# A change to a kernel

A Trainium2 kernel in raw Bass. Each change is traced through the code before it is run; then its result is given, and at the end why.

## The inputs

From the reference program:

~~~python
D_MODEL = 1024
BATCH = 1
SEQ = 512
DEPTH = 1
CTX_LEN = 256
GRID_W = 64
NORM_EPS = 1e-6
RW_HEAD = 64
RW_HEADS = D_MODEL // RW_HEAD
RW_DIM = RW_HEADS * RW_HEAD
RW_DECAY_LORA = 64
RW_AAA_LORA = 64
RW_GATE_LORA = 128
RW_GN_EPS = 64e-5
RW_COLS = 3 * RW_DIM + 2 * RW_DECAY_LORA + 2 * RW_AAA_LORA + RW_GATE_LORA
RW_SPLITS = (RW_DIM, 2 * RW_DIM, 3 * RW_DIM, 3 * RW_DIM + 2 * RW_DECAY_LORA, 3 * RW_DIM + 2 * RW_DECAY_LORA + 2 * RW_AAA_LORA)
SSM_DIM = 2 * D_MODEL
SSM_HEAD = 64
SSM_HEADS = SSM_DIM // SSM_HEAD
SSM_GROUPS = 4
SSM_HPG = SSM_HEADS // SSM_GROUPS
SSM_STATE = 128
SSM_CONV = 5
SSM_CHUNK = 128
SSM_BC = SSM_GROUPS * SSM_STATE
SSM_CONV_DIM = SSM_DIM + 2 * SSM_BC
SSM_COLS = SSM_DIM + SSM_CONV_DIM + 2 * SSM_HEADS
GATE_COLS = 2 * D_MODEL
N_IN = RW_COLS + SSM_COLS + GATE_COLS
IN_SPLITS = (RW_COLS, RW_COLS + SSM_COLS)
N_EXPERTS = 16
EXPERT_FF = 1024
EC_CAPACITY = 2
F32 = jnp.float32
DEPTH_2 = 2
N_MIXERS = 2
N_HGRN_LAYERS = DEPTH_2 // 2
def setup_inputs(seed=0):
    out = dict(first_inputs(seed))
    for name, value in second_inputs(seed + 1).items():
        if name != "x":
            out[name + "_2"] = value
    return out
def setup_inputs(seed=0):
    import zlib
    import numpy as np
    out = dict(_drawn_inputs(seed))
    spreads = {}
    factors = {'norm2_post': 8.0,
     'rw_w2': 3.039,
     'rw_a0': 3.124,
     'rw_ln_w': 6.165,
     'rw_ln_b': 5.531,
     'ssm_conv_b': 2.825,
     'ssm_d': 4.442,
     'ssm_norm': 4.393,
     'ctx_2': 3.279,
     'norm1_g_2': 4.995,
     'norm2_g_2': 2.816,
     'attn_q_gain_2': 8.0,
     'attn_k_gain_2': 8.0,
     'attn_sink_2': 8.0,
     'hgrn_o_gain_2': 8.0,
     'hgrn_lb_logits_2': 6.599,
     'ffn_conv_b_2': 8.0}
    for name, (base, spread) in spreads.items():
        noise = np.random.default_rng([zlib.crc32(name.encode()), seed]).standard_normal(out[name].shape)
        drawn = base * np.exp(spread * noise) if base else spread * noise
        out[name] = jnp.asarray(drawn.astype(out[name].dtype))
    for name, factor in factors.items():
        out[name] = (out[name] * factor).astype(out[name].dtype)
    return out
~~~

## The kernel

This version passes the check below. Parts that the changes do not touch are left out, as marked.

~~~python
from contextlib import ExitStack
import numpy as np
import concourse.bass as bass
from concourse import mybir
F32 = mybir.dt.float32
F32R = mybir.dt.float32r
ALU = mybir.AluOpType
ACT = mybir.ActivationFunctionType
AX = mybir.AxisListType.X
P = 128
BANK = 512
class Stage(ExitStack):
# ... lines 13 to 15 left out
    def sem(self, name):
        self.sems.append(self.nc.alloc_semaphore(name))
        return self.sems[-1]
# ... lines 19 to 26 left out
D = 1024
LAT, CTX = 512, 256
# ... lines 29 to 34 left out
def rwkv(nc, pt, loras, params, edges, consts, ya):
# ... lines 36 to 40 left out
    with Stage(nc) as ctx:
        def sb(n, shape, dt=F32):
            return ctx.enter_context(nc.sbuf_tensor(f"rw_{n}", shape, dt))
        def sem(n):
            return ctx.sem(f"rw_{n}")
# ... lines 46 to 49 left out
        par, col, edge = sb("par", [P, 2, 16]), sb("col", [P, 2, 8]), sb("edge", [P, 8])
        edge_col = sb("edge_col", [P, 4])
        lora_w = sb("lora_w", [P, 2, 3, P])
        ident, blockones, centre = sb("ident", [P, CH]), sb("blockones", [P, CH]), sb("centre", [P, CH])
# ... lines 54 to 57 left out
        work = sb("work", [P, 4, 2, 6, CH + 1])
# ... lines 59 to 71 left out
        big = ctx.enter_context(nc.psum_tensor("rw_big", [P, 8, BANK], F32))
# ... lines 73 to 82 left out
        def split(lv):
            w = 1 << lv
            blocks = [[2 * w, 64 // w]] if w < 64 else []
            return blocks + ([[1, w]] if w > 1 or not blocks else [])
# ... lines 87 to 116 left out
        with nc.Block() as block:
# ... lines 118 to 190 left out
            def _(dve):
# ... lines 192 to 303 left out
                def choose(out, data, lv, first):
                    mask = bass.AP(mask_x, lv * 192 + 64 * first, [[LEVELS * 192, P], [64, 2], [0, 4]] + packed(lv))
                    return dve.copy_predicated(out, mask, data)
# ... lines 307 to 453 left out
            def _(pe):
# ... lines 455 to 535 left out
                def in_halves(b, q, m, lv):
                    part = big[m[0]:m[1], b, q:q + 64]
                    return part if lv in (0, 6) else part.rearrange("p (x w) -> p x w", w=1 << lv)
                def left(i, n):
# ... lines 540 to 670 left out
def ssm(nc, pt, dt_bias, a_log, d_skip, params, consts, u_out):
    with Stage(nc) as ctx:
        def sb(n, shape, dt=F32):
            return ctx.enter_context(nc.sbuf_tensor(f"ss_{n}", shape, dt))
        def sem(n):
            return ctx.sem(f"ss_{n}")
        NG = 4
        ident, tri, ones, one = sb("ident", [P, CH]), sb("tri", [P, 2, CH]), sb("ones", [P, CH]), sb("one", [P, 1])
        ident_r, mask_r = sb("ident_r", [P, CH], F32R), sb("mask_r", [P, 2, 4, CH], F32R)
        bias, alog, skip = sb("bias", [64, 1]), sb("alog", [P, 64]), sb("skip", [P, 32])
        par = sb("par", [P, NG * 6, 8])
# ... lines 682 to 693 left out
        big = ctx.enter_context(nc.psum_tensor("ss_big", [P, 8, 512], F32))
# ... lines 695 to 702 left out
        S = {n: sem(n) for n in names}
# ... lines 704 to 720 left out
        with nc.Block() as block:
            @block.sync
            def _(sp):
                def load_group(g):
# ... lines 725 to 727 left out
                    for a, n, first in ((0, 4, g * 4 + XBC_T), (4, 1, g + XBC_T + 16), (5, 1, g + XBC_T + 20)):
                        sp.dma_start(nat[:, a:a + n, :], pt[first:first + n, :, 0:LAT].rearrange("a p t -> p a t")).then_inc(S["group_in"], 16)
                        sp.dma_start(raw[:, a:a + n, LAT + 4:LAT + 4 + CTX], pt[first:first + n, :, LAT:TOK].rearrange("a p t -> p a t")).then_inc(S["group_in"], 16)
# ... lines 731 to 733 left out
                for dst, src in ((bias[:], dt_bias), (alog[:], a_log), (ident[:], consts["ident"]), (tri[:], consts["tri"]), (ones[:], consts["ones"]),
                                 (skip[:], d_skip), (par[:].rearrange("p (g t) n -> p g t n", g=NG), params.rearrange("g p t n -> p g t n"))):
                    sp.dma_start(dst, src).then_inc(S["const_in"], 16)
# ... lines 737 to 841 left out
            def _(act):
# ... lines 843 to 867 left out
                def y_copy(g, k):
                    c = (2, 1, 3, 0)[k]
                    act.wait_ge(S["tmp_used"], 8 * g + 4 + k + 1)
                    act.copy(ys[:, c], big[:, c, :]).then_inc(S["ys_copied"], 1)
# ... lines 872 to 933 left out
            def _(pool):
                pool.wait_ge(S["kinds_done"], 2)
                for g in range(NG):
                    tok = lambda c: heads(xtok[:, g % 2, 512 * c:512 * c + 512])
                    pool.wait_ge(S["tr_copied"], TURNS * g + 6)
                    for s, (n, d) in enumerate(steps):
# ... lines 940 to 945 left out
                        if s < 4:
                            if 4 * g + s >= 2:
                                pool.wait_ge(S["skip_done"], 4 * g + s - 1)
                            pool.tensor_tensor(heads(xs[:, s % 2]), tok(s), skip[:, GH * g:GH * g + GH].unsqueeze(2).to_broadcast([P, GH, 64]), ALU.mult).then_inc(S["xs_done"], 1)
                        if s == 3:
                            pool.wait_ge(S["tr_copied"], TURNS * g + 7)
                        if n >= 2:
# ... lines 953 to 956 left out
                            for half in range(2):
                                b = 2 * m + half
                                pool.wait_ge(S["exp_done"], b + 1)
                                pool.tensor_tensor(seg[:, b % 4], seg[:, b % 4], cbt[:, g % 2, c].unsqueeze(1).to_broadcast([P, 4, CH]), ALU.mult).then_inc(S["g_done"], 1)
            @block.tensor
            def _(pe):
# ... lines 963 to 1009 left out
                for g in range(NG):
                    more = g + 1 < NG
                    pe.wait_ge(S["tr_copied"], TURNS * g + TURNS)
                    for s, (n, d) in enumerate(steps):
# ... lines 1014 to 1020 left out
                        if s in (2, 3):
                            if g and s == 2:
                                pe.wait_ge(S["out_done"], g)
                            for t in (2 * s - 4, 2 * s - 3):
                                pe.wait_ge(S["xs_done"], 4 * g + t + 1)
                                pe.matmul(big[:, t, :], ident[:], xs[:, t % 2], start=True, stop=False).then_inc(S["skip_done"], 1)
# ... lines 1027 to 1029 left out
                        if n >= 2:
# ... lines 1031 to 1039 left out
                            for half in range(2):
# ... lines 1041 to 1046 left out
                                if 2 * j + half + 2 < 16:
                                    cum_rows(g, 2 * j + half + 2)
                                if more and s >= 10:
                                    turn(g + 1, 3 * (s - 10) + 1 + half)
                            pe.wait_ge(S["tmp_done"], m + 1)
                            pe.matmul(big[:, c, :], ident[:], tmp[:, m % 2], start=False, stop=j >= 4).then_inc(S["tmp_used"], 1)
# ... lines 1053 to 1056 left out
                    for t in range(4):
                        for c in range(4):
                            last = pe.transpose(big[:, t, c * CH:(c + 1) * CH], ys[:, c, t * CH:(t + 1) * CH], ident[:])
                        last.then_inc(S["ty_ready"], 1)
KD = D // P
def silu_columns(nc, name, c_in, c_out):
    with Stage(nc) as ctx:
        n = c_in.shape[1]
        c = ctx.enter_context(nc.sbuf_tensor(f"{name}_c", [P, n], F32))
        s = ctx.enter_context(nc.sbuf_tensor(f"{name}_s", [P, n], F32))
# ... lines 1067 to 1071 left out
                sp.wait_ge(done, 2)
                sp.dma_start(c_out, c[:]).then_inc(moved, 16)
                sp.wait_ge(moved, 32)
            @block.scalar
            def _(act):
                act.wait_ge(moved, 16)
                act.activation(s[:], c[:], ACT.Sigmoid).then_inc(done, 1)
            @block.vector
            def _(dve):
                dve.wait_ge(done, 1)
                dve.tensor_tensor(c[:], c[:], s[:], ALU.mult).then_inc(done, 1)
# ... lines 1083 to 1113 stand in the diff
            "up_ready", "act_done", "hid_done", "turned_ready", "turned_done", "down_ready", "ye_done"))
        back_ready, back_done = sem("back_ready"), sem("back_done")
# ... lines 1116 to 1128 stand in the diff
                for e in range(N_EXP):
                    for kh in range(2):
                        if e:
                            sp.wait_ge(up_ready, 2 * e + kh - 1)
                        load(w13[kh][:, 0], w1, e, kh, w13_in[kh])
                        load(w13[kh][:, 1], w3, e, kh, w13_in[kh])
# ... lines 1135 to 1157 stand in the diff
                last.then_inc(S["rows_ready"], 1)
                pe.wait_ge(S["slots_done"], 1)
# ... lines 1160 to 1204 stand in the diff
                    pe.wait_ge(turned_done, e + 1)
                    if e >= 2:
                        pe.wait_ge(ye_done, 2 * (e - 1))
                    for kh in range(2):
                        pe.wait_ge(w2_in[kh], e * 32 + 32)
                        for k in range(KH):
                            for half in range(2):
                                last = pe.matmul(big[64 * half:64 * half + 64, 6 + par, :], hid_t[:, k, kh], w2s[kh][:, half, k],
# ... lines 1213 to 1235 stand in the diff
                    for half in range(2):
                        act.copy(ye[64 * par:64 * par + 64, pair % 2, half * 512:half * 512 + 512], big[64 * half:64 * half + 64, 6 + par, :]).then_inc(ye_done, 1)
# ... lines 1238 to 1243 stand in the diff
                dve.drain()
                dve.tensor_tensor(aff[:], logits, mx[:].unsqueeze(2).to_broadcast([P, 4, N_EXP]), ALU.subtract)
                dve.drain().then_inc(S["maxed"], 1)
                dve.wait_ge(S["exped"], 1)
                dve.tensor_reduce(mx[:], aff[:], AX, ALU.add)
                dve.drain()
                dve.reciprocal(mx[:], mx[:])
                dve.drain()
# ... lines 1252 to 1263 stand in the diff
                dve.tensor_tensor_scan(work[:, 2], ones[:], work[:, 1], 0.0, ALU.mult, ALU.add)
                dve.drain()
                dve.tensor_tensor(work[:, 2], work[:, 2], work[:, 1], ALU.mult)
                dve.drain().then_inc(S["slots_done"], 1)
# ... lines 1268 to 1284 stand in the diff
                        dve.wait_ge(back_ready, n + 1)
                        bank = big[:, back_bank(e, i), :]
                        if pair:
                            dve.tensor_tensor(res[:, d], res[:, d], bank, ALU.add).then_inc(back_done, 1)
                        else:
                            dve.tensor_copy(res[:, d], bank).then_inc(back_done, 1)
                for e in range(N_EXP):
                    par, pair = e % 2, e // 2
                    dve.wait_ge(act_done, e + 1)
                    dve.tensor_tensor(sg[:], sg[:], big[:, 2 * par, :], ALU.mult)
                    dve.drain()
                    if e:
                        dve.wait_ge(turned_ready, e)
# ... lines 1298 to 1318 stand in the diff
ATT_SCALE = HD ** -0.5
def attention(nc, qkv, sinks, gains, consts, o_out):
    GROUPS, BLOCKS = 4, 6
    PLAN = [("pair", n) for n in range(3)] + [("sums_q", 0), ("sums_k", 0)] + [("pair", n) for n in range(3, 7)] + [("turn", 0)] + [("pair", n) for n in range(7, 12)]
    slots = [("sums_q", 0, 0), ("sums_k", 0, 0), ("turn", 0, 0)]
    for grp in range(GROUPS):
        for kind, n in PLAN:
            if kind == "pair":
                slots.append((kind, grp, n))
            elif grp + 1 < GROUPS:
                slots.append((kind, grp + 1, 0))
    PAIRS = 12
    N_PAIRS = GROUPS * PAIRS
    with Stage(nc) as ctx:
        def sb(n, shape, dt=F32):
            return ctx.enter_context(nc.sbuf_tensor(f"at_{n}", shape, dt))
        ident, blockones, turn = sb("ident", [P, CH]), sb("blockones", [P, CH]), sb("turn", [P, CH])
# ... lines 1336 to 1346 left out
        big = ctx.enter_context(nc.psum_tensor("at_big", [P, 8, 512], F32))
        flat = big[:].rearrange("p b n -> p (b n)")
        T_BANK, O_BANK = 6, 7
        S = {n: ctx.sem(f"at_{n}") for n in (
            "first_in const_in eps_done head_in0 head_in1 consts_done squares sums_ready rstd_logs rstd_done vt_copied normed turn_ready cos_done roped shared_done scores maxed exped den_done scaled "
            "pt_ready pt_copied pt_copied_act pv_ready o_copied stored0 stored1").split()}
# ... lines 1353 to 1391 left out
        with nc.Block() as block:
            @block.sync
            def _(sp):
                def load(g):
                    if g >= 2:
                        sp.wait_ge(S["scores"], PAIRS * (g - 1))
                    sp.dma_start(x[:, g % 2, 0:2], qkv[g * 256:(g + 1) * 256, :].rearrange("(a p) t -> p a t", p=P)).then_inc(S[f"head_in{g % 2}"], 16)
                    for half in range(2):
                        sp.dma_start(x[64 * half:64 * half + 64, g % 2, 2], qkv[1024 + g * 64:1088 + g * 64, :]).then_inc(S[f"head_in{g % 2}"], 16)
                    sp.dma_start(v[:, g % 2], qkv[1280 + g * 64:1344 + g * 64, :]).then_inc(S[f"head_in{g % 2}"], 16)
                load(0)
                for dst, src in ((blockones[:], consts["blockones"]), (ident[:], consts["ident"]), (gain[:], gains), (turn[:], consts["turn"])):
                    sp.dma_start(dst, src).then_inc(S["first_in"], 16)
                for dst, src in ((cos[:], consts["cos"]), (sin[:], consts["sin"]), (mask[:], consts["window"]), (sink[:], sinks)):
                    sp.dma_start(dst, src).then_inc(S["const_in"], 16)
                load(1)
                for g in range(GROUPS):
                    if g + 2 < GROUPS:
                        load(g + 2)
                    sp.wait_ge(S["o_copied"], PAIRS * (g + 1))
                    sp.dma_start(o_out[g * 256:(g + 1) * 256, :].rearrange("(a p) t -> p a t", p=P), o[:, g % 2]).then_inc(S[f"stored{g % 2}"], 16)
                for half in range(2):
                    sp.wait_ge(S[f"stored{half}"], 8 * GROUPS)
            @block.vector
            def _(dve):
# ... lines 1417 to 1437 left out
                def maxima(s):
# ... lines 1439 to 1445 left out
                    dve.drain().then_inc(S["maxed"], 1)
                def denominators(s):
                    dve.wait_ge(S["exped"], index(s) + 1)
# ... lines 1449 to 1478 left out
            def _(act):
# ... lines 1480 to 1485 left out
                def logs(s):
# ... lines 1487 to 1493 left out
                    act.copy(vt[:, g % 2].rearrange("p c n -> p (c n)"), region(s, 1024, 1408)).then_inc(S["vt_copied"], 1)
# ... lines 1495 to 1497 left out
                def exponentials(s):
                    n = index(s)
                    act.wait_ge(S["maxed"], n + 1)
# ... lines 1501 to 1505 left out
                    act.drain().then_inc(S["exped"], 1)
                def copy_turned(s):
# ... lines 1508 to 1510 left out
                    act.copy(pt_s[:, n % 2, tiles[0] * CH:(tiles[-1] + 1) * CH], big[:, T_BANK, 0:len(tiles) * CH]).then_inc(S["pt_copied_act"], 1)
                def outputs(s):
# ... lines 1513 to 1518 left out
                    act.copy(o[:, g % 2, a, b * CH:(b + 1) * CH], big[:, O_BANK, 0:CH]).then_inc(S["o_copied"], 1)
# ... lines 1520 to 1533 left out
            def _(pool):
                def cosines(g):
                    pool.wait_ge(S["normed"], g + 1)
                    pool.wait_ge(S["consts_done"], 1)
                    pool.tensor_tensor(rstd[:, :, 0:LAT], x[:, g % 2, :, 0:LAT], cos[:].unsqueeze(1).to_broadcast([P, 3, LAT]), ALU.mult).then_inc(S["cos_done"], 1)
                def scale(s):
                    w = width(pair_of(s)[1])
                    pool.wait_ge(S["den_done"], index(s) + 1)
                    for h in range(2):
                        pool.tensor_tensor(probs(s)[:, h], probs(s)[:, h], stat(s, 10 + h, 11 + h).to_broadcast([P, w]), ALU.mult).then_inc(S["scaled"], 1)
# ... lines 1544 to 1551 left out
            def _(pe):
                def set_free(s):
# ... lines 1554 to 1556 left out
                    if k == "pair":
                        pe.wait_ge(S["exped"], index(s) + 1)
# ... lines 1559 to 1582 left out
                def scores(s):
# ... lines 1584 to 1589 left out
                    def product(h, lo_col, hi_col, key, first):
                        half = slice(64 * h, 64 * h + 64)
# ... lines 1592 to 1666 left out
def raw_and_low(ctx, name, shape):
    with ctx.nc.sbuf_tensor(f"{name}_raw", shape, F32) as raw:
        pass
    return raw, ctx.enter_context(ctx.nc.sbuf_tensor(f"{name}_lo", shape, F32R))
class WeightUnits:
    def __init__(self, ctx, name, units, slots, size):
        nc = ctx.nc
        self.units, self.slots = units, slots
        self.w_hi = [ctx.enter_context(nc.sbuf_tensor(f"{name}_w_hi{s}", [P, size], F32R)) for s in range(slots)]
        self.w_raw, self.w_lo = zip(*(raw_and_low(ctx, f"{name}_w{s}", [P, size]) for s in range(slots)))
        self.loaded = [ctx.sem(f"{name}_w_loaded{s}") for s in range(slots)]
# ... lines 1678 to 1707 left out
def ffn_chain(nc, name, tokens, o_in, w_o, x_in, up, conv, down, x_out, gate_mod, first, second, tail=()):
# ... lines 1709 to 1719 left out
    for w, dst, toks in tail:
# ... lines 1721 to 1723 left out
    with Stage(nc) as ctx:
        def sb(n, shape, dt=F32):
            return ctx.enter_context(nc.sbuf_tensor(f"{name}_{n}", shape, dt))
        def sem(n):
            return ctx.sem(f"{name}_{n}")
# ... lines 1729 to 1744 left out
        loaded, mods_done = sem("loaded"), sem("mods_done")
# ... lines 1746 to 1985 left out
    def __init__(self, ctx, name, count, sq, rstd, sums, ones, eps, on_pe=False):
# ... lines 1987 to 2024 left out
def merge_chain(nc, name, ya, w_a, yb, b_gain, w_b, gates, w_out, x_in, x_out, h_out, mods, post, gain, ones_in):
# ... lines 2026 to 2032 left out
    with Stage(nc) as ctx:
        def sb(n, shape, dt=F32):
            return ctx.enter_context(nc.sbuf_tensor(f"{name}_{n}", shape, dt))
        def sem(n):
            return ctx.sem(f"{name}_{n}")
# ... lines 2038 to 2058 left out
        ga_in, loaded, x_in_done = sem("ga_in"), sem("loaded"), sem("x_in")
# ... lines 2060 to 2243 left out
        sb = lambda n, shape: ctx.enter_context(nc.sbuf_tensor(f"{name}_{n}", shape, F32))
# ... lines 2245 to 2273 left out
def norm_chain(nc, name, tokens, x_in, x_out, mods, kinds, gain, shift, scale, ones_in, tail, post=None, rows=None):
    spans = [(0, LAT)] + ([(LAT, TOK)] if tokens > LAT else [])
    units, outs = [], []
    for w_t, dst, toks in tail:
# ... lines 2278 to 2280 left out
    with Stage(nc) as ctx:
        def sb(n, shape, dt=F32):
            return ctx.enter_context(nc.sbuf_tensor(f"{name}_{n}", shape, dt))
        def sem(n):
            return ctx.sem(f"{name}_{n}")
# ... lines 2286 to 2299 left out
        loaded, consts_done, x_done, scaled, shifted, h_ready, out_free = (sem(n) for n in (
# ... lines 2301 to 2304 left out
        consts = [(mod[:, 1, 0:kinds].rearrange("p k s -> p (k s)"), mods[0][:, 0:2 * kinds]),
# ... lines 2306 to 2311 left out
        if rows is not None:
# ... lines 2313 to 2315 left out
            for j, (_, _, toks) in enumerate(outs):
                used += toks
                first = made
# ... lines 2319 to 2478 left out
HG = 8
F_T, I_T, Q_T, G_T = 0, 16, 24, 32
HALVES = (64, 32, 16, 8, 4, 2, 1)
def hgrn(nc, hp, lb_logits, gain, consts, out):
    LEVELS = 7
    ORDER = ((4, 5, 0, 1, 2, 3), (5, 4, 3, 2, 1, 0))
    with Stage(nc) as ctx:
        def sb(n, shape, dt=F32):
            return ctx.enter_context(nc.sbuf_tensor(f"hg_{n}", shape, dt))
        def sem(n):
            return ctx.sem(f"hg_{n}")
        ident, ones = sb("ident", [P, CH]), sb("ones", [P, CH])
        span_raw, span = sb("span_raw", [P, 2, 9, CH]), sb("span", [P, 2, 9, CH], F32R)
        mask_x = sb("mask_x", [P, LEVELS, 3, 64], mybir.dt.uint8)
        logits, lb, gains, eps = sb("logits", [P, 2, HG]), sb("lb", [P, 3, HG]), sb("gains", [P, 1]), sb("eps", [P, 1])
# ... lines 2494 to 2505 left out
        big = ctx.enter_context(nc.psum_tensor("hg_big", [P, 8, BANK], F32))
# ... lines 2507 to 2514 left out
        lm_done, pair_ready, sel_done = (sem(n) for n in ("lm_done", "pair_ready", "sel_done"))
        o_ready, o_copied, sum_ready, rstd_done, out_done, stored = (sem(n) for n in ("o_ready", "o_copied", "sum_ready", "rstd_done", "out_done", "stored"))
        FILLS, PAIRS = 12, 8
# ... lines 2518 to 2535 left out
        with nc.Block() as block:
# ... lines 2537 to 2639 left out
            def _(dve):
# ... lines 2641 to 2643 left out
                dve.tensor_tensor(lb[:, 1], logits[:, 1], logits[:, 0], ALU.subtract).then_inc(lb_ready, 1)
# ... lines 2645 to 2656 left out
                def low(i):
                    for n in range(3):
                        dve.wait_ge(hi_done, 3 * i + n + 1)
                        part = slice(4 * n, 4 * n + 4)
                        dve.tensor_tensor(g_lo[:, part], big[:, n].rearrange("p (c n) -> p c n", n=CH), g_hi[:, part].bitcast(F32), ALU.subtract).then_inc(lo_done, 1)
# ... lines 2662 to 2673 left out
                def weigh(i, n):
                    s, lv = i % 2, level_of(n)
                    part = lev[:, s, :, lv].rearrange("p d c n -> p d (c n)")
# ... lines 2677 to 2681 left out
                def choose(i, n):
                    dve.wait_ge(pair_ready, PAIRS * i + n + 1)
                    b = 4 + n % 2
                    if n == 0:
                        if i:
                            dve.wait_ge(o_ready, i)
                        dve.tensor_tensor(a[:], big[:, b].rearrange("p (c n) -> p c n", n=CH), ident[:].unsqueeze(1).to_broadcast([P, 4, CH]), ALU.mult).then_inc(sel_done, 1)
                        return
                    lv = level_of(n)
                    dst = bass.AP(a, 0, [[4 * CH, P], [1 << lv, 2], [CH, 4]] + blocks(lv))
                    mask = bass.AP(mask_x, lv * 192, [[LEVELS * 192, P], [64, 2], [0, 4]] + packed(lv))
                    data = bass.AP(big, b * BANK, [[8 * BANK, P], [256, 2], [64, 4]] + packed(lv))
                    dve.drain()
                    dve.copy_predicated(dst, mask, data).then_inc(sel_done, 1)
# ... lines 2696 to 2742 left out
            def _(pe):
# ... lines 2744 to 2775 left out
                def turn(i, n):
# ... lines 2777 to 2786 left out
                    for m in range((4, 4, 4, 4, 2)[n]):
                        if n < 3:
                            d, c = divmod(4 * n + m, 6)
                            src = kd[:, d, c]
                        else:
                            c = 4 * (n - 3) + m
                            src = v[:, i % 2, c * CH:(c + 1) * CH]
                        last = pe.transpose(big[:, 6 + n % 2, m * CH:(m + 1) * CH], src, ident[:])
                    last.then_inc(tr_ready, 1)
                def pair(i, n):
# ... lines 2797 to 2799 left out
                    if PAIRS * i + n >= 2:
                        pe.wait_ge(sel_done, PAIRS * i + n - 1)
                    if n == 0:
                        pe.wait_ge(kq_done, i + 1)
                        for c in range(4):
                            part = slice(c * CH, (c + 1) * CH)
# ... lines 2806 to 2829 left out
                def outputs(i):
                    pe.wait_ge(st_done, 5 * i + 5)
                    pe.wait_ge(sel_done, PAIRS * i + PAIRS)
# ... lines 2833 to 2838 left out
                def total(i):
                    pe.wait_ge(o_copied, i + 1)
                    pe.wait_ge(sel_done, PAIRS * i + PAIRS)
# ... lines 2842 to 2866 left out
def modulation(nc, name, w, cond, consts, out, groups):
    QUARTERS, COLS = 4, 4
    SLOTS = 2
    with Stage(nc) as ctx:
        sb = lambda n, shape: ctx.enter_context(nc.sbuf_tensor(f"{name}_{n}", shape, F32))
        sem = lambda n: ctx.sem(f"{name}_{n}")
        w_slot = [sb(f"w{s}", [P, KD, BANK]) for s in range(SLOTS)]
        x, ident, fold = sb("x", [P, KD, 2]), sb("ident", [P, P]), sb("fold", [P, 2])
# ... lines 2875 to 2882 left out
        def each(eng, step, first=0):
# ... lines 2884 to 2886 left out
        with nc.Block() as block:
            @block.sync
            def _(sp):
# ... lines 2890 to 2895 left out
                sp.dma_start(ident[:], consts["ident"]).then_inc(x_loaded, 16)
# ... lines 2897 to 2920 left out
            def _(act):
                act.sem_inc(sums_ready, 2)
                act.sem_inc(turned_ready, 2)
                def copy_sums(g, s, i):
                    act.wait_ge(acc_ready, g + 1)
                    act.wait_ge(turned_ready, g + 1)
                    act.copy(sums[s][:], acc[s][:]).then_inc(sums_ready, 1)
# ... lines 2928 to 2944 left out
def shape_constants():
    f=np.float32
    eye=np.eye(P,dtype=f)
# ... lines 2948 to 2951 left out
    def level(k):
        blk,half=2<<k,1<<k
        return ((a//blk==b//blk)&(a%blk<half)&(b%blk>=half)).astype(f)
# ... lines 2955 to 2957 left out
    c["ident"]=eye
# ... lines 2959 to 2966 left out
    for i in range(P):
        if i%32<16: turn[i+16,i]=-1
        else: turn[i-16,i]=1
    c["turn"]=turn
    dy=[level(k) for k in range(6,-1,-1)]
    c["pairs"]=np.stack([np.stack(dy+[eye],1),np.stack([m.T for m in dy]+[eye],1)],1)
    inv=(np.float32(10000.0)**(-np.arange(16,dtype=f)/np.float32(16))).astype(f)
    t=np.arange(512)
    pos=np.where((np.arange(P)[:,None]%64)<32,(t//64)[None],(t%64)[None]).astype(f)
    ang=pos*inv[np.arange(P)%16][:,None]
    c["cos"],c["sin"]=np.cos(ang),np.sin(ang)
# ... lines 2978 to 2983 stand in the diff
        mid=(b//(2<<k))*(2<<k)+(1<<k)
        fwd.append(np.where(b>=mid,(a>=mid)&(a<=b),(a>b)&(a<mid)))
        bwd.append(np.where(b>=mid,(a>=mid)&(a<b),(a>=b)&(a<mid)))
    c["spans"]=np.ascontiguousarray(np.stack([np.stack(fwd+[a<=b,a>b],1),np.stack(bwd+[a>=b,a<b],1)],1),f)
    row,q=np.arange(P)[:,None],np.arange(64)[None]
    same=[(row//(2<<k)==q//(1<<k)) for k in range(7)]
    second=[(row%(2<<k)>=(1<<k)) for k in range(7)]
    c["mask_x"]=np.ascontiguousarray(np.stack([np.stack([s&t,s&~t,s&t],1) for s,t in zip(same,second)],1),np.uint8)
    return c
SHIFT1, SCALE1, GATE1, SHIFT2, SCALE2, GATE2 = (KD * n for n in range(6))
FF = 2816
def program(nc, a, out):
    def scratch(name, shape):
        return nc.dram_tensor(name, shape, F32).ap()
# ... lines 2998 to 3003 left out
    h = scratch("h", [D, TOK])
    pt = scratch("pt", [84, P, TOK])
    ya, yb_raw = scratch("ya", [KD, P, LAT]), scratch("yb_raw", [16, P, LAT])
    x1, moe_out = scratch("x1", [D, LAT]), scratch("moe", [D, LAT])
    x2, x4 = scratch("x2", [D, TOK]), scratch("x4", [D, TOK])
    qkv, att = scratch("qkv", [1536, TOK]), scratch("att", [D, TOK])
# ... lines 3010 to 3015 left out
    first, second, second_ctx = (0, 0), (1, 0), (2, 1)
    mod_blocks = [(b, [first]) for b in range(32)] + [(32 + b, [second, second_ctx] if b < 64 else [second]) for b in range(96)]
# ... lines 3018 to 3037 left out
def layouts(i):
# ... lines 3039 to 3063 left out
    part = lambda first, n: w[:, first:first + n]
# ... lines 3065 to 3108 left out
~~~

## The check

Each version is built for the chip and then run in the instruction-level simulator with its race detector on. The run must end, and the outputs must be finite and agree with the reference within bounds. A version can fail by a data race, a semaphore race, a deadlock, NaN or inf, wrong values, a read of memory that it has not written, or a refusal by the build. The simulator fills memory that was never written with NaN and refuses most reads of bytes that still belong to an earlier tile.

## Change 1, to the kernel above

~~~diff
--- before.py
+++ after.py
@@ -1083,31 +1083,35 @@
 N_EXP, CAP = 16, 64
 def moe(nc, h_in, router, w1, w3, w2, consts, out):
     KH = KD // 2
+    PAIRS = N_EXP // 2
     with Stage(nc) as ctx:
-        def sb(n, shape):
-            return ctx.enter_context(nc.sbuf_tensor(f"ex_{n}", shape, F32))
+        def sb(n, shape, dt=F32):
+            return ctx.enter_context(nc.sbuf_tensor(f"ex_{n}", shape, dt))
         def sem(n):
             return ctx.sem(f"ex_{n}")
-        ht, htok = sb("ht", [P, KD, LAT]), sb("htok", [P, 4, D])
+        def over(n, shape, dt, first):
+            return nc.alloc_sbuf_tensor_at(f"ex_{n}", shape, dt, offset=first)
+        ht_at = -(-nc.sbuf_base // 32) * 32
+        ht = sb("ht", [P, KD, LAT])
+        lo_at = ht_at + KD * LAT * 4
+        htok_lo, htok_hi = sb("htok_lo", [P, 4, D], F32R), sb("htok_hi", [P, 4, D], F32R)
+        onehot, sel = over("onehot", [P, 2, 4, 512], F32R, ht_at), over("sel", [P, PAIRS, LAT], F32, lo_at)
         wr, ident = sb("wr", [P, KD, N_EXP]), sb("ident", [P, P])
-        slots = sb("slots", [P, CAP])
-        aff, mx, work = sb("aff", [P, 4, N_EXP]), sb("mx", [P, 4]), sb("work", [N_EXP, 3, LAT])
+        pick, slots, slot_of = sb("pick", [N_EXP, PAIRS, P]), sb("slots", [P, CAP]), sb("slot_of", [P, 1])
+        aff, mx, work = sb("aff", [P, 4, N_EXP]), sb("mx", [P, 4]), sb("work", [N_EXP, 4, LAT])
         top = sb("top", [N_EXP, 8, 8])
         ones = sb("ones", [N_EXP, LAT])
         slot_t = sb("slot_t", [P, 4, N_EXP])
-        xe, sel = sb("xe", [P, KD, N_EXP * CAP]), sb("sel", [P, KD, LAT])
-        xe_now = [sb(f"xe_now{s}", [P, KD, CAP]) for s in range(2)]
+        xe = sb("xe", [P, KD, N_EXP * CAP])
         w13 = [sb(f"w13_{s}", [P, 2, 2, KH, 512]) for s in range(2)]
         w2s = [sb(f"w2_{s}", [P, 2, KH, 512]) for s in range(2)]
-        onehot, weighted = (w2s[s][:].rearrange("p h k n -> p (h k n)").rearrange("p (t n) -> p t n", t=4) for s in range(2))
         sg, hid = sb("sg", [P, 512]), sb("hid", [P, 512])
         hid_t = sb("hid_t", [P, KH, 2, CAP])
         ye = sb("ye", [P, 2, D])
         res = ht
         big = ctx.enter_context(nc.psum_tensor("ex_big", [P, 8, 512], F32))
         S = {n: ctx.sem(f"ro_{n}") for n in (
-            "loaded logits maxed exped aff_done rows_ready slots_done cols_ready hot_done weighted_done ht_ready ht_copied xe_ready xe_copied sel_ready sel_copied").split()}
-        xe_ready = sem("xe_ready")
+            "loaded ht_in logits maxed exped aff_done rows_ready slots_done cols_ready hot_done ht_ready ht_copied ht_split xe_ready xe_copied sel_ready sel_done").split()}
         w13_in = [sem(f"w13_in{s}") for s in range(2)]
         w2_in = [sem(f"w2_in{s}") for s in range(2)]
         up_ready, act_done, hid_done, turned_ready, turned_done, down_ready, ye_done = (sem(n) for n in (
@@ -1116,13 +1120,16 @@
         stored = sem("stored")
         def back_bank(e, i):
             return (4 + (e + 1) % 2, 6 + e % 2)[i % 2]
+        def gather_bank(n):
+            return 4 + n % 2 if n < KD else back_bank((n - KD) // 4, n)
         with nc.Block() as block:
             @block.sync
             def _(sp):
+                sp.dma_start(ident[:], consts["ident"]).then_inc(S["loaded"], 16)
                 sp.dma_start(wr[:], router.rearrange("(k p) e -> p k e", p=P)).then_inc(S["loaded"], 16)
-                sp.dma_start(ident[:], consts["ident"]).then_inc(S["loaded"], 16)
-                sp.dma_start(slots[:], consts["slots"]).then_inc(S["loaded"], 16)
-                sp.dma_start(ht[:], h_in[:, 0:LAT].rearrange("(k p) t -> p k t", p=P)).then_inc(S["loaded"], 16)
+                sp.dma_start(ht[:], h_in[:, 0:LAT].rearrange("(k p) t -> p k t", p=P)).then_inc(S["ht_in"], 16)
+                for dst, src in ((slots[:], consts["slots"]), (slot_of[:], consts["slot_of"]), (pick[:], consts["pick"])):
+                    sp.dma_start(dst, src).then_inc(S["loaded"], 16)
                 def load(slot, w, e, kh, done):
                     for half in range(2):
                         sp.dma_start(slot[:, half], w[e, half, :, kh * KH:(kh + 1) * KH]).then_inc(done, 16)
@@ -1135,23 +1142,22 @@
                     for kh in range(2):
                         if e:
                             sp.wait_ge(down_ready, 2 * e + kh - 1)
-                        elif kh == 0:
-                            sp.wait_ge(S["sel_copied"], 8)
                         load(w2s[kh], w2, e, kh, w2_in[kh])
             @block.tensor
             def _(pe):
-                pe.wait_ge(S["loaded"], 64)
+                pe.wait_ge(S["loaded"], 80)
+                pe.wait_ge(S["ht_in"], 16)
+                for n in range(8):
+                    t, half = n // 2, n % 2
+                    if n >= 6:
+                        pe.wait_ge(S["ht_split"], n - 5)
+                    for q in range(4):
+                        last = pe.transpose(big[:, 2 + n % 6, q * P:(q + 1) * P], ht[:, 4 * half + q, t * P:(t + 1) * P], ident[:])
+                    last.then_inc(S["ht_ready"], 1)
                 for t in range(4):
                     for k in range(KD):
                         last = pe.matmul(big[:, 0, t * 16:t * 16 + 16], ht[:, k, t * P:(t + 1) * P], wr[:, k], start=(k == 0), stop=(k == KD - 1))
                 last.then_inc(S["logits"], 1)
-                for n in range(8):
-                    t, half = n // 2, n % 2
-                    if n >= 2:
-                        pe.wait_ge(S["ht_copied"], n - 1)
-                    for q in range(4):
-                        last = pe.transpose(big[:, 2 + n % 2, q * P:(q + 1) * P], ht[:, 4 * half + q, t * P:(t + 1) * P], ident[:])
-                    last.then_inc(S["ht_ready"], 1)
                 pe.wait_ge(S["aff_done"], 1)
                 for t in range(4):
                     last = pe.transpose(big[0:N_EXP, 1, t * P:(t + 1) * P], aff[:, t], ident[:])
@@ -1160,45 +1166,56 @@
                 for t in range(4):
                     last = pe.transpose(big[:, 0, t * 16:t * 16 + 16], work[:, 2, t * P:(t + 1) * P], ident[0:N_EXP, 0:N_EXP])
                 last.then_inc(S["cols_ready"], 1)
-                pe.wait_ge(S["ht_copied"], 8)
-                pe.wait_ge(S["hot_done"], 1)
-                for n in range(16):
-                    k, half = n // 2, n % 2
+                pe.wait_ge(S["ht_split"], 8)
+                def gather(n):
+                    half, k = n // KD, n % KD
+                    if k == 0:
+                        pe.wait_ge(S["hot_done"], half + 1)
                     if n >= 2:
                         pe.wait_ge(S["xe_copied"], n - 1)
                     for t in range(4):
-                        last = pe.matmul(big[:, 4 + n % 2, :], htok[:, t, k * P:(k + 1) * P], onehot[:, t, half * 512:half * 512 + 512], start=(t == 0), stop=(t == 3))
+                        for part in (htok_hi, htok_lo):
+                            last = pe.matmul(big[:, gather_bank(n), :], part[:, t, k * P:(k + 1) * P], onehot[:, half, t], start=(t == 0 and part is htok_hi), stop=(t == 3 and part is htok_lo))
                     last.then_inc(S["xe_ready"], 1)
-                pe.wait_ge(S["weighted_done"], 1)
-                for n in range(8):
-                    if n >= 2:
-                        pe.wait_ge(S["sel_copied"], n - 1)
-                    for t in range(4):
-                        last = pe.transpose(big[:, 6 + n % 2, t * P:(t + 1) * P], weighted[:, t, n * P:(n + 1) * P], ident[:])
-                    last.then_inc(S["sel_ready"], 1)
+                def choose(e, pair):
+                    pe.matmul(big[:, back_bank(e, 0), :], pick[:, pair], work[:, 2], start=True, stop=True)
+                    pe.matmul(big[:, back_bank(e, 1), :], pick[:, pair], work[:, 3], start=True, stop=True).then_inc(S["sel_ready"], 1)
                 def bring_back(e, pair, ds):
                     for i, d in enumerate(ds):
                         n = KD * pair + d
                         if n >= 2:
                             pe.wait_ge(back_done, n - 1)
                         pe.matmul(big[:, back_bank(e, i), :], ye[:, pair % 2, d * P:(d + 1) * P], sel[:, pair], start=True, stop=True).then_inc(back_ready, 1)
+                for n in range(KD):
+                    gather(n)
                 for e in range(N_EXP):
                     par, pair = e % 2, e // 2
-                    pe.wait_ge(xe_ready, e + 1)
+                    if e == 0:
+                        pe.wait_ge(S["xe_copied"], KD)
+                    if e == KD:
+                        pe.wait_ge(S["xe_copied"], 2 * KD)
                     for kh in range(2):
                         pe.wait_ge(w13_in[kh], e * 64 + 64)
                         for k in range(KH):
                             for m in range(2):
                                 for half in range(2):
-                                    last = pe.matmul(big[64 * half:64 * half + 64, 2 * par + m, :], xe_now[par][:, kh * KH + k],
+                                    last = pe.matmul(big[64 * half:64 * half + 64, 2 * par + m, :], xe[:, kh * KH + k, e * CAP:(e + 1) * CAP],
                                                      w13[kh][:, m, half, k], start=(kh == 0 and k == 0), stop=(kh == 1 and k == KH - 1))
                         last.then_inc(up_ready, 1)
                     if pair:
-                        pe.wait_ge(S["sel_copied"], 8)
                         pe.wait_ge(ye_done, 4 * pair)
+                        pe.wait_ge(S["sel_done"], pair)
                         bring_back(e, pair - 1, range(4 * par, 4 * par + 4))
                         pe.wait_ge(back_done, KD * (pair - 1) + 4 * par + 4)
+                    else:
+                        for n in range(KD + 4 * e, KD + 4 * e + 4):
+                            gather(n)
+                        pe.wait_ge(S["xe_copied"], KD + 4 * e + 4)
+                    if par:
+                        choose(e, pair)
                     pe.wait_ge(hid_done, e + 1)
+                    if par:
+                        pe.wait_ge(S["sel_done"], pair + 1)
                     for j in range(KH):
                         last = pe.transpose(big[:, 4 + par, j * P:(j + 1) * P], hid[:, j * P:(j + 1) * P], ident[:])
                     last.then_inc(turned_ready, 1)
@@ -1213,23 +1230,29 @@
                                                  start=(kh == 0 and k == 0), stop=(kh == 1 and k == KH - 1))
                         last.then_inc(down_ready, 1)
                 pe.wait_ge(ye_done, 2 * N_EXP)
-                bring_back(N_EXP, N_EXP // 2 - 1, range(KD))
+                bring_back(N_EXP, PAIRS - 1, range(KD))
             @block.scalar
             def _(act):
+                for n in range(8):
+                    act.wait_ge(S["ht_ready"], n + 1)
+                    act.copy(htok_hi[:, n // 2, (n % 2) * 512:(n % 2) * 512 + 512], big[:, 2 + n % 6, :]).then_inc(S["ht_copied"], 1)
                 act.wait_ge(S["maxed"], 1)
                 act.activation(aff[:], aff[:], ACT.Exp).then_inc(S["exped"], 1)
-                for n in range(8):
-                    act.wait_ge(S["ht_ready"], n + 1)
-                    act.copy(htok[:, n // 2, (n % 2) * 512:(n % 2) * 512 + 512], big[:, 2 + n % 2, :]).then_inc(S["ht_copied"], 1)
-                for n in range(16):
+                def gathered(n):
+                    half, k = n // KD, n % KD
                     act.wait_ge(S["xe_ready"], n + 1)
-                    act.copy(xe[:, n // 2, (n % 2) * 512:(n % 2) * 512 + 512], big[:, 4 + n % 2, :]).then_inc(S["xe_copied"], 1)
+                    act.copy(xe[:, k, half * 512:half * 512 + 512], big[:, gather_bank(n), :]).then_inc(S["xe_copied"], 1)
+                for n in range(KD):
+                    gathered(n)
                 for e in range(N_EXP):
                     par, pair = e % 2, e // 2
                     act.wait_ge(up_ready, 2 * e + 2)
                     if e:
                         act.wait_ge(hid_done, e)
                     act.activation(sg[:], big[:, 2 * par, :], ACT.Sigmoid).then_inc(act_done, 1)
+                    if pair == 0:
+                        for n in range(KD + 4 * e, KD + 4 * e + 4):
+                            gathered(n)
                     act.wait_ge(down_ready, 2 * e + 2)
                     if pair >= 2:
                         act.wait_ge(back_ready, KD * (pair - 1))
@@ -1238,6 +1261,10 @@
             @block.vector
             def _(dve):
                 dve.memset(ones[:], 1.0)
+                for n in range(8):
+                    dve.wait_ge(S["ht_copied"], n + 1)
+                    part = (slice(None), n // 2, slice((n % 2) * 512, (n % 2) * 512 + 512))
+                    dve.tensor_tensor(htok_lo[part], big[:, 2 + n % 6, :], htok_hi[part].bitcast(F32), ALU.subtract).then_inc(S["ht_split"], 1)
                 dve.wait_ge(S["logits"], 1)
                 logits = big[:, 0, 0:64].rearrange("p (t e) -> p t e", e=N_EXP)
                 dve.tensor_reduce(mx[:], logits, AX, ALU.max)
@@ -1252,12 +1279,13 @@
                 dve.tensor_tensor(aff[:], aff[:], mx[:].unsqueeze(2).to_broadcast([P, 4, N_EXP]), ALU.mult)
                 dve.drain().then_inc(S["aff_done"], 1)
                 dve.wait_ge(S["rows_ready"], 1)
-                dve.tensor_copy(work[:, 0], big[0:N_EXP, 1, :])
+                dve.tensor_copy(work[:, 3], big[0:N_EXP, 1, :])
                 for r in range(8):
                     dve.drain()
-                    dve.max(out=top[:, r], in_=work[:, 0])
+                    left = work[:, 0 if r else 3]
+                    dve.max(out=top[:, r], in_=left)
                     dve.drain()
-                    dve.match_replace(out=work[:, 0], in_to_replace=top[:, r], in_values=work[:, 0], imm_value=-1.0)
+                    dve.match_replace(out=work[:, 0], in_to_replace=top[:, r], in_values=left, imm_value=-1.0)
                 dve.drain()
                 dve.tensor_scalar(work[:, 1], work[:, 0], 0.0, None, ALU.is_lt)
                 dve.drain()
@@ -1268,17 +1296,16 @@
                 dve.wait_ge(S["cols_ready"], 1)
                 dve.tensor_copy(slot_t[:], big[:, 0, 0:64].rearrange("p (t e) -> p t e", e=N_EXP))
                 dve.drain()
-                for t in range(4):
-                    dve.tensor_tensor(onehot[:, t].rearrange("p (e c) -> p e c", c=CAP), slot_t[:, t].unsqueeze(2).to_broadcast([P, N_EXP, CAP]),
-                                      slots[:].unsqueeze(1).to_broadcast([P, N_EXP, CAP]), ALU.is_equal)
-                dve.drain().then_inc(S["hot_done"], 1)
-                for t in range(4):
-                    dve.tensor_tensor(weighted[:, t].rearrange("p (e c) -> p e c", c=CAP), onehot[:, t].rearrange("p (e c) -> p e c", c=CAP),
-                                      aff[:, t].unsqueeze(2).to_broadcast([P, N_EXP, CAP]), ALU.mult)
-                dve.drain().then_inc(S["weighted_done"], 1)
-                for n in range(8):
-                    dve.wait_ge(S["sel_ready"], n + 1)
-                    dve.tensor_copy(sel[:, n], big[:, 6 + n % 2, :]).then_inc(S["sel_copied"], 1)
+                for half in range(2):
+                    for t in range(4):
+                        last = dve.tensor_tensor(onehot[:, half, t].rearrange("p (e c) -> p e c", c=CAP), slot_t[:, t, 8 * half:8 * half + 8].unsqueeze(2).to_broadcast([P, 8, CAP]),
+                                                 slots[:].unsqueeze(1).to_broadcast([P, 8, CAP]), ALU.is_equal)
+                    last.then_inc(S["hot_done"], 1)
+                def chosen(e, pair):
+                    dve.wait_ge(S["sel_ready"], pair + 1)
+                    dve.tensor_scalar(sel[:, pair], big[:, back_bank(e, 0), :], slot_of[:, 0:1], None, ALU.is_equal)
+                    dve.drain()
+                    dve.tensor_tensor(sel[:, pair], sel[:, pair], big[:, back_bank(e, 1), :], ALU.mult).then_inc(S["sel_done"], 1)
                 def add_back(e, pair, ds):
                     for i, d in enumerate(ds):
                         n = KD * pair + d
@@ -1298,21 +1325,18 @@
                     dve.tensor_tensor(hid[:], sg[:], big[:, 2 * par + 1, :], ALU.mult).then_inc(hid_done, 1)
                     if pair:
                         add_back(e, pair - 1, range(4 * par, 4 * par + 4))
+                    if par:
+                        chosen(e, pair)
                     dve.wait_ge(turned_ready, e + 1)
                     if e:
                         dve.wait_ge(down_ready, 2 * e)
                     dve.tensor_copy(hid_t[:].rearrange("p k h c -> p (k h c)"), big[:, 4 + par, :]).then_inc(turned_done, 1)
                 dve.drain()
-                add_back(N_EXP, N_EXP // 2 - 1, range(KD))
+                add_back(N_EXP, PAIRS - 1, range(KD))
             @block.gpsimd
             def _(pool):
-                pool.wait_ge(S["xe_copied"], 16)
-                for e in range(N_EXP):
-                    if e >= 2:
-                        pool.wait_ge(up_ready, 2 * (e - 1))
-                    pool.tensor_copy(xe_now[e % 2][:], xe[:, :, e * CAP:(e + 1) * CAP]).then_inc(xe_ready, 1)
                 for d in range(0, KD, 2):
-                    pool.wait_ge(back_done, KD * (N_EXP // 2 - 1) + d + 2)
+                    pool.wait_ge(back_done, KD * (PAIRS - 1) + d + 2)
                     pool.dma_start(out[d * P:(d + 2) * P, :].rearrange("(k p) t -> p k t", p=P), res[:, d:d + 2]).then_inc(stored, 16)
                 pool.wait_ge(stored, 16 * KD // 2)
 HQ, HD = 16, 64
@@ -2978,6 +3002,8 @@
     q,k=np.indices((P,3*CH)); k=k-CH
     c["window"]=np.where(np.abs(q-k)<=CH,0.0,-1e30)
     c["slots"]=np.broadcast_to(np.arange(1,65,dtype=f),(P,64))
+    c["slot_of"]=(np.arange(P,dtype=f)%64+1)[:,None]
+    c["pick"]=np.repeat(np.eye(16,dtype=f),64,axis=1).reshape(16,8,P)
     c={k:np.ascontiguousarray(v,f) for k,v in c.items()}
     fwd,bwd=[],[]
     for k in range(7):
~~~

### Trace

1. The diff, in order.
   - Allocations: `ht`, `htok_lo`, `htok_hi`; `onehot` is placed over `ht` and `sel` over `htok_lo`. New: `pick`, `slot_of`, `work` with 4 rows. Gone: `xe_now`, `weighted`, and `onehot` inside `w2s`.
   - Semaphores: `ht_in`, `ht_split`, `sel_done` added; `weighted_done`, `sel_copied` and the second `xe_ready` gone. `gather_bank` is new.
   - sync: five const loads, `ht_in` separate, the w2 wait removed.
   - PE: transposes on banks 2 to 7 before the logits, `gather`, `choose`, new waits.
   - ACT: `htok_hi` copies first, second-half gather copies inside experts 0 and 1.
   - DVE: `htok_lo`, row 3 of `work`, `onehot` by halves, `chosen`.
   - gpsimd: the `xe_now` copies go. Constants `slot_of` and `pick` come.

2. Space, in bytes per partition: three token buffers 49152; `wr`, `ident` 1024; `pick` 4096; `slots` 256; `slot_of` 32; `aff` 256; `mx` 32; `work` 8192; `top` 256; `ones` 2048; `slot_t` 256; `xe` 32768; `w13` 65536; `w2s` 32768; `sg`, `hid` 4096; `hid_t` 2048; `ye` 8192. The sum is 211008. The Trainium skill's SBUF page gives about 208 KiB usable, 212992, so 1984 remain for whatever lies below `ht_at`. The old sum is 208928. It fits unless the base is large; the base itself is not printed.

3. Overlay sizes: `onehot` is 2*4*512*4 = 16384, equal to `ht`; `sel` is 8*512*4 = 16384, equal to `htok_lo`. `lo_at = ht_at + KD * LAT * 4` adds 16384, still a multiple of 32. `ht_at` rounds `nc.sbuf_base` up to 32, which matches a padded allocator.

4. Loads: five loads of 16 into `loaded` give 80, and PE waits 80 and `ht_in` 16. Do DVE's reads of `slots` and `slot_of` follow them? They come after `cols_ready` and `sel_ready`, both from PE after that wait. Ordered.

5. Token transposes: n=0..5 use banks 2..7, n=6 bank 2, n=7 bank 3. n=6 waits `ht_split` 1, n=7 waits 2. ACT reads bank n, then DVE reads it after `ht_copied` n+1, so the two never read one bank together. ACT copies all eight before `maxed`, DVE splits all eight before `logits`; PE needs neither `exped` nor `maxed` for them. No cycle.

6. Operands of the split: ACT writes `htok_hi` as F32R; DVE subtracts its F32 view from one PSUM tensor and writes `htok_lo` as F32R. `onehot` is also F32R, so both matmul operands agree in dtype. Values 0 and 1 survive rounding, and hi plus lo recovers the token.

7. `onehot` over `ht`: PE's last reads of `ht` are the logits matmuls. DVE writes `onehot` after `cols_ready`, a later PE instruction. MATMULs complete in program order by the skill's tensor page, so the old reads are done.

8. Is `last.then_inc(S["hot_done"], 1)` enough where a drain stood? Four writes go to disjoint t slices and the fourth carries the increment. The skill describes VectorE as strict FIFO, its next op starting after the pipe empties, and an engine-attached increment as firing on completion. The fourth completion therefore covers t=0..2. `slot_t` itself is drained before them. The reader is PE, which waits 1 for half 0 and 2 for half 1.

9. First gathers: n=0..7 alternate banks 4 and 5, and n waits `xe_copied` n-1, so n=2 waits for copy 0. `ht_split` 8 frees banks 4 and 5 first. Start is on t=0 hi, stop on t=3 lo, one group per bank. Expert 0 waits `xe_copied` 8 and reads `xe` columns 0 to 63, all k written.

10. Second gathers: `back_bank(0, .)` is 5, 6 and `back_bank(1, .)` is 4, 7.
   - n=8 uses bank 5; n=7 also used it, and its own wait is only 7. The question closes on `pe.wait_ge(S["xe_copied"], KD)` at e=0.
   - n=10 waits 9, so bank 5 has been copied. After n=11, PE waits 12; down output then takes bank 6 safely.
   - n=12 uses bank 4, whose hidden transpose was read before `turned_done` 1. n=13 uses bank 7, free since `ht_split` 8. PE waits 16 afterwards.
   ACT serves n=8..11 after the e=0 sigmoid and before `down_ready` 2; PE issued the up product before them, so both advance. Experts 0 to 7 read columns below 512, the new copies write from 512; e=8 has its wait at 16.

11. Up banks 0 and 1 at e=0: `slot_t` was copied from bank 0 before `hot_done`, and bank 1 was read before `slots_done`. Both precede in PE's stream.

12. `choose(1, 0)`: writes banks 4 and 7 after `xe_copied` 16. DVE `chosen` reads both; PE waits `sel_done` 1 before transposing into bank 5 and before down output in bank 7. DVE reaches `chosen` after `hid_done` 2 and before `turned_ready` 2; PE issued the choose before waiting. At e=3, `choose(3, 1)` follows `back_done` 8 and sits on 4 and 7 again. At e=15 it gives `sel_done` 8, which orders the final bring-back.

13. `sel` over `htok_lo`: the last reader is gather 15 at e=1, ahead of `choose(1, 0)` in PE order, and DVE writes `sel` after `sel_ready` 1. `res = ht` over `onehot`: the first write is at e=2 after `back_ready` 1, again later than gather 15. Both overlays are ordered.

14. Bring-back e=2: banks 5 and 6. `turned_done` 2 cleared bank 5, `ye_done` 4 cleared 6, `sel_done` 1 covers `sel[:, 0]`. At e=3 banks 4 and 7 are cleared by `turned_done` 3 and `ye_done` 4. The last call with e=16 uses 5, 6 after `ye_done` 32.

15. Values: `pick` column pair*128+p is one for expert 2*pair + p//64. The bank then holds that expert's slot row and affinity row. `slot_of` is p%64+1, slots count 1..64, and unselected tokens are 0. The product is the old weighted one-hot, matching `ye` at partition 64*par. Row 3 is kept since r=0 reads row 3 and writes row 0 in full; both rows precede `slots_done`. The multiply has one PSUM input, and a drain separates the two `sel` operations.

16. Removed waits: `sel_copied` guarded `w2s` only while it held `onehot`; that use is gone. The `xe_now` reuse waits go with the buffer. The output waits `back_done` 56+d+2, unchanged in value since PAIRS is 8.

17. Weighing: no fault has been found. The riskiest access is the DVE write of `sel` over `htok_lo`, closed by `dve.wait_ge(S["sel_ready"], pair + 1)`. What remains is the narrow space margin and the placed allocation, whose behaviour is not printed. The forecast is a pass.

Verdict before the run: it passes the check (chance of passing: 84 in 100).

### Result

The version passed the check. It also gave the right result on a Trainium2 chip.

## Why change 1 passed

A near version failed with a data race:

~~~text
PsumBankConflict: PSUM bank conflict (core 0): Activation READ(ex_big) and the earlier DVE READ(ex_big) both use PSUM bank 1, partitions 0-31, and nothing orders them: the earlier instruction is DVE instruction #2105 and engine Activation is only synchronized with DVE instructions through #2104.
Prior Instruction I-25664 : DVE TensorCopy wait:S[ro_rows_ready]>=1 out=[dt.float32@ex_work_set:[[2048, 16], [1, 512]]] in=[dt.float32@ex_big_set+512:[[4096, 16], [1, 512]]] 
Current Instruction I-25492 : ACT TensorCopy wait:S[ro_rows_ready]>=1 out=[dt.float32@ex_work_set+1536:[[2048, 16], [1, 512]]] in=[dt.float32@ex_big_set+512:[[4096, 16], [1, 512]]]  update:S[ro_rows_copied]++1
~~~

From that version to this one (the hunks that bear on the fault; one other is left out):

~~~diff
--- before.py
+++ after.py
@@ -1239,6 +1239,4 @@
                 act.wait_ge(S["maxed"], 1)
                 act.activation(aff[:], aff[:], ACT.Exp).then_inc(S["exped"], 1)
-                act.wait_ge(S["rows_ready"], 1)
-                act.copy(work[:, 3], big[0:N_EXP, 1, :]).then_inc(S["rows_copied"], 1)
                 def gathered(n):
                     half, k = n // KD, n % KD
@@ -1282,10 +1280,11 @@
                 dve.drain().then_inc(S["aff_done"], 1)
                 dve.wait_ge(S["rows_ready"], 1)
-                dve.tensor_copy(work[:, 0], big[0:N_EXP, 1, :])
+                dve.tensor_copy(work[:, 3], big[0:N_EXP, 1, :])
                 for r in range(8):
                     dve.drain()
-                    dve.max(out=top[:, r], in_=work[:, 0])
+                    left = work[:, 0 if r else 3]
+                    dve.max(out=top[:, r], in_=left)
                     dve.drain()
-                    dve.match_replace(out=work[:, 0], in_to_replace=top[:, r], in_values=work[:, 0], imm_value=-1.0)
+                    dve.match_replace(out=work[:, 0], in_to_replace=top[:, r], in_values=left, imm_value=-1.0)
                 dve.drain()
                 dve.tensor_scalar(work[:, 1], work[:, 0], 0.0, None, ALU.is_lt)
@@ -1295,5 +1294,4 @@
                 dve.tensor_tensor(work[:, 2], work[:, 2], work[:, 1], ALU.mult)
                 dve.drain().then_inc(S["slots_done"], 1)
-                dve.wait_ge(S["rows_copied"], 1)
                 dve.wait_ge(S["cols_ready"], 1)
                 dve.tensor_copy(slot_t[:], big[:, 0, 0:64].rearrange("p (t e) -> p t e", e=N_EXP))
~~~

The place most easily broken is the copy of the affinity rows out of PSUM bank 1. The change needs the untouched rows in `work[:, 3]` and a working row that the top-k loop may overwrite. After `rows_ready`, the printed code has one reader of the affinity rows in that bank: `dve.tensor_copy(work[:, 3], big[0:N_EXP, 1, :])`. Round 0 takes `left` from row 3 and `match_replace` writes row 0 in full, so row 3 survives for `choose`, which PE issues after `slots_done`.

The near version shows what that one line prevents. There DVE copied bank 1 into row 0 and `act.copy(work[:, 3], big[0:N_EXP, 1, :])` read the same bank. Both waited only for `S[ro_rows_ready]>=1`. The message says that nothing orders DVE instruction #2105 and the ACT read. Its `rows_copied` wait stood on DVE only after `slots_done`, too late to order the two reads.

The deciding rule is in the message and in the Trainium skill's PSUM page: two engines may not use one bank and quadrant unordered, reads against reads included.

The overlays and the banks of `choose` hold through PE order and semaphores: `onehot` over `ht` follows the logits matmuls, `sel` over `htok_lo` follows gather 15 and `sel_ready`, and `sel_done` holds the banks of `choose` until DVE has read them.

The trace in hindsight. The forecast was right. Steps 11 and 15 cover the deciding spot: bank 1 is read before `slots_done`, and row 3 is kept. Neither names the hazard of a second reader, which the near version had. Steps 7, 12 and 13 close the overlays and the shared banks. Step 16 is false in "guarded `w2s` only while it held `onehot`": `w2s[0]` held `onehot` and `w2s[1]` held `weighted`; both uses are gone. The sum of 211008 bytes and the margin of 1984 recount correctly. The unseen base below `ht_at` and the placed allocation were open doubts; the build and the simulator run settle them for this version, and the chip result was right as well.

To carry over. When a change keeps a second copy of data read from PSUM, check that all engines reading that bank and quadrant are ordered with each other, since a shared wait on the producer does not order two readers.
